# A change to a kernel

A Trainium2 kernel in raw Bass. Each change is traced through the code before it is run; then its result is given, and at the end why.

## The inputs

From the reference program:

~~~python
D_MODEL = 2048
BATCH = 1
SEQ = 256
DEPTH = 1
N_MIXERS = 4
GROUP_WIDTH = D_MODEL // N_MIXERS
N_HEADS_GLA = 4
N_HEADS_GDN = 4
N_POOL_GROUPS = 4
N_HEADS_FOX = 4
HEAD_DIM = GROUP_WIDTH // 4
GLA_KEY_DIM = HEAD_DIM // 2
GLA_GATE_RANK = 16
GLA_GATE_TAU = 16.0
GDN_CONV = 4
POOL_WINDOWS = (2, 4, 8, 16)
POOL_GROUP_DIM = GROUP_WIDTH // N_POOL_GROUPS
CHUNK = 64
FOX_BLOCK = 128
D_FF = 256 * int(math.ceil(8 * D_MODEL / 3 / 256))
FFN_CONV = 3
EPS = 1e-6
IN_SPLITS = (
    N_HEADS_GLA * GLA_KEY_DIM,
    N_HEADS_GLA * GLA_KEY_DIM,
    GROUP_WIDTH,
    GROUP_WIDTH,
    GLA_GATE_RANK,
    3 * GROUP_WIDTH,
    GROUP_WIDTH,
    N_HEADS_GDN,
    N_HEADS_GDN,
    GROUP_WIDTH,
    GROUP_WIDTH,
    GROUP_WIDTH,
    GROUP_WIDTH,
    N_HEADS_FOX,
)
IN_WIDTH = sum(IN_SPLITS)
SPLIT_IDX = tuple(sum(IN_SPLITS[:i + 1]) for i in range(len(IN_SPLITS) - 1))
HEAD_DIM_2 = 64
NSA_HEADS = 16
NSA_KV_HEADS = 2
NSA_HPG = NSA_HEADS // NSA_KV_HEADS
NEG = -1e30
def setup_inputs(seed=0):
    out = dict(first_inputs(seed))
    for name, value in second_inputs(seed + 1).items():
        if name != "x":
            out[name + "_2"] = value
    return out
def setup_inputs(seed=0):
    import zlib
    import numpy as np
    out = dict(_drawn_inputs(seed))
    spreads = {}
    factors = {'gla_w_lr': 3.4,
     'gla_b_lr': 8.0,
     'gla_norm': 4.491,
     'gdn_a_log': 6.163,
     'gdn_norm': 5.134,
     'pool_scale': 3.726,
     'fox_f_bias': 116.848,
     'ffn_conv_b': 8.0,
     'attn_norm_2': 7.218,
     'cmp_pos_k_2': 8.0,
     'sinks_2': 38.136,
     'ffn_norm_2': 41.7,
     'final_norm_2': 22.082,
     'cmp_pos_v_2': 8.0}
    for name, (base, spread) in spreads.items():
        noise = np.random.default_rng([zlib.crc32(name.encode()), seed]).standard_normal(out[name].shape)
        drawn = base * np.exp(spread * noise) if base else spread * noise
        out[name] = jnp.asarray(drawn.astype(out[name].dtype))
    for name, factor in factors.items():
        out[name] = (out[name] * factor).astype(out[name].dtype)
    return out
~~~

## The kernel

This version passes the check below. Parts that the changes do not touch are left out, as marked.

~~~python
from contextlib import ExitStack
import concourse.bass as bass
import numpy as np
from concourse import mybir
ALU = mybir.AluOpType
ACT = mybir.ActivationFunctionType
F32 = mybir.dt.float32
I32 = mybir.dt.int32
U32 = mybir.dt.uint32
X_AXIS = mybir.AxisListType.X
P = 128
T = 256
NT = T // P
D = 2048
KT = D // P
NB = 512
SLOTS = 4
KS = KT // SLOTS
HD = 128
DK = 64
CH = 64
# ... lines 22 to 34 left out
BLK = {}
_b = 0
for _n, _c in (("in1", 12), ("out1", 4), ("up", 22), ("down", 22), ("in2", 7), ("out2", 8), ("wq", 4)):
    BLK[_n] = _b
# ... lines 39 to 45 left out
VEC = {
# ... lines 47 to 54 left out
def tables():
# ... lines 56 to 58 left out
    cols = {}
# ... lines 60 to 69 left out
    row, col = i[:, None] % CH, np.arange(CH)[None, :]
# ... lines 71 to 95 left out
    at, off = {}, 0
    for name, c in cols.items():
        at[name] = (off, c.shape[1])
        off += c.shape[1]
    return at, np.concatenate([np.asarray(c, np.float32) for c in cols.values()], axis=1)
TAB_AT, TAB = tables()
# ... lines 102 to 114 stand in the diff
}
STEPS |= {f"load{s}": ((f"mod_slot{s}", 12 * 2 * 16), (f"row{s}", 0)) for s in range(4)}
STEPS |= {f"reuse{s}": ((name, n), (f"free{s}", 0)) for s, (name, n) in enumerate((
    ("pair_diff", 4), ("pair_exp", 4), ("pair_q", 4), ("pair_used", 4), ("inv_off", 5), ("inv_x", 10), ("inv_x_out", 10), ("inv_delta", 10)))}
STEPS |= {"reuse8": (("inv_new", 10), ("weights", 0))}
# ... lines 120 to 122 left out
        self.eng, self.at, self.own, self.n, self.turn = eng, at, own, {}, None
    def __call__(self, ins, name=None, wait=True):
# ... lines 125 to 131 left out
        self.per, self.turn, self.before = per, i, dict(self.n)
# ... lines 133 to 138 left out
def build(nc, a, out, scratch, shifted):
    ctx = ExitStack()
    sb = lambda n, s, d=F32: ctx.enter_context(nc.sbuf_tensor(n, s, d))
    sems = {}
    def sem(name):
        name = STEP_OF[name][0] if name in STEP_OF else name
        if name not in sems:
            sems[name] = ctx.enter_context(nc.semaphore(name))
        return sems[name]
    def at(name, n):
        return sem(name), n + STEP_OF[name][1] if name in STEP_OF else n
    tab = sb("tab", [P, TAB.shape[1]])
    tb = lambda name, w=None: tab[:, TAB_AT[name][0]:TAB_AT[name][0] + (w or TAB_AT[name][1])]
    ident = tb("ident")
# ... lines 153 to 155 left out
    vc = lambda name, k=0, n=1: vcols[:, VEC[name][0], VEC[name][1] + k:VEC[name][1] + k + n]
    small = sb("small", [P, 4 + 4 + 4 + 16])
    x = sb("x", [P, NT, D])
    ring = sb("ring", [P, SLOTS, KS, NB])
    hT = sb("hT", [P, KT, T])
    yT = sb("yT", [P, KT, T])
    xs = yT[:].rearrange("p k t -> p (k t)").rearrange("p (t d) -> p t d", t=NT)
# ... lines 163 to 166 left out
    stat = sb("stat", [P, 32])
    arena = sb("arena", [P, 12800])
    ps = ctx.enter_context(nc.psum_tensor("ps", [P, 8, NB], F32))
# ... lines 170 to 207 left out
    TURNS = [(FOX_Q, P, 2, "act"), (FOX_Q + 256, P, 2, "act"), (FOX_K, P, 2, "vec"), (FOX_K + 256, P, 2, "vec"),
# ... lines 209 to 229 left out
    DOWN_BANK = ({"P1": 4, "P2": 2, "P3": 0, "P4": 6, "P5": 5, "P6": 3, "P7": 1}, {"P1": 7, "P2": 4, "P3": 2, "P4": 3, "P5": 1, "P6": 5, "P7": 0})
    down_slot = lambda step: at(f"slot{step % SLOTS}", 16 * BLK["down"] + 32 * (step // SLOTS + 1))
    down_used = lambda steps: at("unit_used", DOWN_BASE + 2 * steps)
    PARTS = 7
# ... lines 234 to 245 left out
    PAIRS_K = KS // 2
# ... lines 247 to 254 left out
    up_p1 = vrows[:].rearrange("p a b -> p (a b)").rearrange("p (m n) -> p m n", m=2)
    up_slot_used = lambda q: at("unit_used", UP_BASE + q)
    up_in = lambda q: at(f"slot{q % SLOTS}", 16 * (BLK["up"] + q // SLOTS + 1))
    OUT2_HALF = KT // 2
    OUT2_STEPS = 2 * OUT2_HALF
    OUT2_BASE = SLOTS * BLK["out2"]
    OUT2_BANK = ({"P1": 0, "P2": 3, "P3": 4, "P4": 6, "P5": 1, "P6": 5, "P7": 2}, {"P1": 7, "P2": 0, "P3": 3, "P4": 5, "P5": 2, "P6": 1, "P7": 4})
    out2_slot = lambda step: at(f"slot{step % SLOTS}", 16 * BLK["out2"] + 32 * (step // SLOTS + 1))
    out2_used = lambda steps: at("unit_used", OUT2_BASE + 2 * steps)
    out2_t = lambda step, n: at("out2_sums", 4 * step + n + (1 if step >= 2 else 0) + (PARTS if step > OUT2_HALF else 0))
    out2_part = lambda half, n: at("out2_sums", 1 + 4 * (OUT2_HALF + 1 if half == 0 else OUT2_STEPS) + PARTS * half + n)
# ... lines 266 to 272 stand in the diff
    UNITS = [(t, br) for t in range(NT) for br in BRANCHES]
    NU = len(UNITS)
    at_unit = lambda i, past, u: i * NU + (past * NU + u)
    kv_head = lambda past, u: (past + u // NU) // 4
# ... lines 277 to 280 left out
    in2_cols = lambda pos: slice(NB * IN2[pos], min(NB * IN2[pos] + NB, W2))
# ... lines 282 to 291 left out
    HEADS, TOP = 8, 16
    PICKS = HEADS * TOP
    SIDES = 2 * HEADS
    peer = carve(arena[:], {"q": (2, 2, T), "score": (HEADS, 2, P), "sum": (1, TOP * TOP), "hot": (TOP, TOP), "val": (2, TOP), "at_f": (2, TOP),
                            "hi_f": (1, TOP), "lo_f": (1, TOP), "e1": (1, TOP), "e2": (1, TOP)})
    later = gates[:, 0, :].rearrange("p (c n) -> p c n", n=P)
# ... lines 298 to 301 left out
    EARLY = 4
# ... lines 303 to 313 left out
    wq_first = [near_rows[q].rearrange("p (k n) -> p k n", n=NB) for q in range(SLOTS)]
# ... lines 315 to 322 left out
    def _(sp):
# ... lines 324 to 326 left out
        def slot_load(view, u, s, first, cols, w, turn=0):
            if not first:
                sp.wait_ge(*at("unit_used", turn + (u + s - SLOTS + 1)))
            sp.dma_start(ring[:, s, :, 0:w], view[:, KS * s:KS * (s + 1), cols]).then_inc(sem(f"slot{s}"), 16)
# ... lines 331 to 350 left out
        def first_load(q, b):
            if q:
                sp.wait_ge(*at("unit_used", SLOTS * (q - 1) + b + 1))
            sp.dma_start(ring[:, b, :, 0:FIRST], w1v["w_in"][:, KS * q:KS * (q + 1), FIRST * b:FIRST * (b + 1)]).then_inc(sem(f"slot{b}"), 16)
        def in2_loads(first, end):
            for b in range(first, end):
                w = min(NB, W2 - NB * IN2[b])
                for q in range(SLOTS):
                    if b:
                        slot_load(w1v["w_in_2"], (BLK["in2"] + b) * SLOTS, q, False, in2_cols(b), w)
                    else:
                        sp.wait_ge(*down_used(DOWN_STEPS - SLOTS + q + 1))
                        sp.dma_start(ring[:, q, :, 0:w], w1v["w_in_2"][:, KS * IN2_ORDER[q]:KS * (IN2_ORDER[q] + 1), in2_cols(b)]).then_inc(sem(f"slot{q}"), 16)
# ... lines 364 to 375 left out
        sp.wait_ge(*at("unit_used", SLOTS * BLK["out1"]))
        load("mixer_w_in", w_lr, a["gla_w_lr"])
        load("mixer_w_in", pool["pw"], a["pool_w"].rearrange("g c d -> c g d"))
        def out1_load(u):
            b, part = OUT1[u]
            if u >= SLOTS:
                sp.wait_ge(*at("unit_used", SLOTS * BLK["out1"] + u - SLOTS + 1))
            sp.dma_start(ring[:, u % SLOTS, :, :], w1v["w_out"][:, KS * part:KS * (part + 1), NB * b:NB * (b + 1)]).then_inc(sem(f"slot{u % SLOTS}"), 16)
# ... lines 384 to 387 left out
        for half in range(2):
# ... lines 389 to 400 left out
        for step in range(DOWN_STEPS):
# ... lines 402 to 422 left out
        for step in range(OUT2_STEPS):
# ... lines 424 to 451 left out
    def _(pool_eng):
        def mod_load(cols, j):
            pool_eng.dma_start(mod["ring"][:, j % 4], w_mod[:, 2 * j:2 * j + 2, cols]).then_inc(sem(f"mod_slot{j % 4}"), 16)
# ... lines 455 to 502 left out
        def scaled(i, past, u):
# ... lines 504 to 536 left out
    def _(act):
        link = Chain(act, at, "act_chain")
# ... lines 539 to 541 left out
        def norm(n, scaled=True, summed=False):
            for t in range(0 if summed else NT):
                act.activation(xs[:, t], x[:, t], ACT.Square, accum_out=stat[:, t:t + 1]).then_inc(sem("squares"), 1)
            act.wait_ge(*at("mean_sq", n + 1))
            act.activation(stat[:, 4:6], stat[:, 2:4], ACT.Sqrt).then_inc(sem("root"), 1)
            if not scaled:
                return
            act.wait_ge(*at("squares", 2 * n + 2))
            act.wait_ge(*at("rstd", n + 1))
            act.activation(xs[:, 1], x[:, 1], ACT.Copy, scale=stat[:, 7:8]).then_inc(sem("xs_act"), 1)
# ... lines 552 to 558 left out
                ins.then_inc(sem("hT_act"), 1)
        def raw_cols(n, g, bank, scale, quarter=None):
            act.wait_ge(*at("hT_turned", 16 + 4 * (n - 2) + g + 1))
            for k in range(KS):
                f = KS * (g if quarter is None else quarter) + k
                ins = act.activation(hT[:, f, :], ps[:, bank + k // 2, T * (k % 2):T * (k % 2 + 1)], ACT.Copy, scale=scale[:, f:f + 1])
            ins.then_inc(sem("hT_act"), 1)
# ... lines 566 to 594 left out
            ins.then_inc(sem("hT_act"), 1)
# ... lines 596 to 616 left out
        for h in range(4):
            for t in range(NT):
                part = fox["logit"][:, h, (0, P)[t]:(P, 3 * P)[t]]
# ... lines 620 to 722 left out
        def residual_evac(blk, ev):
            for i in range(4):
                if i:
                    act.wait_ge(*at("added", i))
# ... lines 727 to 729 left out
                act.wait_ge(*at("unit_used", SLOTS * blk + OUT1_LAST[i][1]))
                act.copy(ffn["y"][:, 0, :], ps[:, OUT1_BANK(i), :]).then_inc(sem("evac_act"), 1)
        act.wait_ge(*at("mix_out", 4))
        residual_evac(BLK["out1"], EVB["out1"])
        act.wait_ge(*at("x_done", 1))
        part_square(3).then_inc(sem("squares"), 2)
        norm(1, summed=True)
        norm_cols(1, mod_col[:, 48:64], mod_col[:, 32:48])
        act.wait_ge(*at("ffn_credit", 1))
        def first_product(i, m):
            act.wait_ge(*at("unit_used", i * 8 + SLOTS * (BLK["up"] + m + 1)))
            act.copy(up_p1[:, m], up_ps(m, UP_PLACE["P1"], 1)).then_inc(sem("up_p1"), 1)
        def conv_group(i):
            first_product(i, 0)
            act.wait_ge(*at("gate_free", i + 2))
            act.wait_ge(*at("act_out", i + 1))
# ... lines 746 to 750 left out
            if i is LAST_GROUP:
                for q in range(2, 4):
                    act.wait_ge(*at("gate_sum", q + 1))
                    act.copy(gate_pairs[:, q], ps[:, 2 * q - 4:2 * q - 2, :]).then_inc(sem("gate_out"), 1)
# ... lines 755 to 759 left out
        for half in range(2):
            act.wait_ge(*down_used(HALF_K * (half + 1)))
            act.copy(corner[:, 0], ps[:, DOWN_BANK[half]["P1"], :]).then_inc(sem("down_p1"), 1)
        for g in range(4):
            raw_cols(2, g, IN2_TURN[g], vc("attn_norm", 0, 16), IN2_ORDER[g])
        act.wait_ge(*at("x_done", 5))
        norm(2, scaled=False)
        act.wait_ge(*at("x_done", 6))
        norm(3, scaled=False)
        act.wait_ge(*at("xs_vec", 3))
        def in2_evac(pos):
            act.wait_ge(*at("unit_used", SLOTS * (BLK["in2"] + pos + 1)))
            cols = in2_cols(pos)
            act.activation(p2[:, 0, cols], ps[:, 2 * (pos % 2), 0:cols.stop - cols.start], ACT.Copy, scale=stat[:, 8:9]).then_inc(sem("evac_act"), 1)
# ... lines 774 to 786 left out
        def softmax_exp(i, past, u):
# ... lines 788 to 792 left out
            for h in range(2):
                ins = act.activation(hyb["p"][:, u % 4, h, 0:n], ps[:, u % 4, T * h:T * h + n], ACT.Exp, bias=hst["least"][:, u % NU, h:h + 1], scale=-1.0,
                                     accum_out=hst["sum"][:, u % NU, h:h + 1])
# ... lines 796 to 801 left out
        def turned_out(i, past, u, more):
# ... lines 803 to 809 left out
            act.copy(hyb["pT"][0:r, u % 2, 0:n, :], ps[0:r, 4 + u % 2, 0:P * n].rearrange("p (a b) -> p a b", b=P)).then_inc(sem("att_pT"), 1)
# ... lines 811 to 818 left out
        def attended(i, past, k, u):
            act.wait_ge(*at("att_pv", at_unit(i, past, u + 2)))
            act.copy(yT[:, bass.ds(i + (past + 8 * k), 1), :], ps[:, 6 + k, 0:T].unsqueeze(1)).then_inc(sem("att_out"), 1)
# ... lines 822 to 829 left out
        with act.Fori(0, 6) as i:
            head_pair(i, 1)
        head_pair(0, 7, False)
        for k in range(2):
# ... lines 834 to 850 stand in the diff
                act.wait_ge(*at("x_done", 8 + 2 * t + half))
# ... lines 852 to 872 stand in the diff
        best_exp(1)
        for g in range(GS):
            act.wait_ge(*at("h_done", g + 1))
            h = peer["h"][:, 0, TOP * g:TOP * (g + 1)]
            act.activation(h, h, ACT.Gelu_apprx_tanh).then_inc(sem("h_gelu"), 1)
            act.wait_ge(*at("weights", g + 1))
            if g:
                act.wait_ge(*v_added(g - 1))
            for j, r in enumerate(by_pe(g)):
                act.activation(diag[:, j, :], ident, ACT.Copy, scale=peer["weight"][:, 0, TOP * g + r:TOP * g + r + 1]).then_inc(sem("diag_out"), 1)
            if g == HEADS + 1:
# ... lines 884 to 891 left out
    def _(pe):
        pe.wait_ge(*at("tab_in", 32))
        pe.matmul(ps[0:32, 6, 0:384], rel[:], tb("bucket")[0:32, :], start=True, stop=True).then_inc(sem("bias_rows_ps"), 1)
        flat_acc = mod["acc"].rearrange("p a b -> p (a b)")
        def mod_sums(used, first, n, dst, fresh):
# ... lines 897 to 899 left out
            ins.then_inc(sem("mod_sum"), 1)
        def norm_turn(n):
            pe.wait_ge(*at("xs_vec", n + 1))
            pe.wait_ge(*at("xs_act", n + 1))
            for g in range(8):
                if g >= 4:
                    pe.wait_ge(sem("hT_vec" if g % 2 else "hT_act"), n * 4 + (g - 4) // 2 + 1)
# ... lines 907 to 911 left out
            pe.wait_ge(*at("hT_act", n * 4 + 4))
            pe.wait_ge(*at("hT_vec", n * 4 + 4))
        def raw_turn(n, g, bank):
            for k in range(KS):
                for t in range(NT):
                    f = KS * g + k
                    ins = pe.transpose(ps[:, bank + k // 2, T * (k % 2) + P * t:T * (k % 2) + P * (t + 1)], x[:, t, P * f:P * (f + 1)], ident)
            ins.then_inc(sem("hT_turned"), 1)
        def project(lhs, blk, ev, n, tail, by_vec=True, begin=None, order=range(SLOTS)):
            def one(i, step, b, w, between=None):
# ... lines 922 to 924 left out
                for s in range(SLOTS):
# ... lines 926 to 932 left out
                    ins.then_inc(sem("unit_used"), 1)
# ... lines 934 to 959 left out
        ins.then_inc(sem("vec_T"), 1)
# ... lines 961 to 963 left out
        for q in range(SLOTS):
            mod_sums((q + 1) * MOD_UNITS, 8 * q, 8, ps[:, 7, FIRST + 8 * q:FIRST + 8 * q + 8], q == 0)
            pe.wait_ge(*at("hT_act", q + 1))
            pe.wait_ge(*at("hT_vec", q + 1))
            for b in range(SLOTS):
# ... lines 969 to 973 left out
                ins.then_inc(sem("unit_used"), 1)
        project(hT, BLK["in1"] + SLOTS, EVB["in1"] + SLOTS, 7, W1 - SLOTS * FIRST - 7 * NB, by_vec=False)
        def turn(g, banks=4):
            col, w, tiles, _ = TURNS[g]
# ... lines 978 to 1000 left out
        for h in range(4):
            bank = (4, 7)[h % 2]
# ... lines 1003 to 1007 left out
        def fox_values(h):
            bank = (4, 7)[h % 2]
# ... lines 1010 to 1044 left out
        def out1_unit(u, bank, start=False, stop=False):
# ... lines 1046 to 1050 left out
            ins.then_inc(sem("unit_used"), 1)
# ... lines 1052 to 1061 left out
                    ins.then_inc(sem("unit_used"), 1)
# ... lines 1063 to 1138 left out
            ins.then_inc(sem("gate_sum"), 1)
# ... lines 1140 to 1144 left out
        ins.then_inc(sem("qk_sum"), 1)
# ... lines 1146 to 1156 left out
        ins.then_inc(sem("gdn_rows"), 1)
# ... lines 1158 to 1164 left out
        ins.then_inc(sem("gdn_kk"), 1)
# ... lines 1166 to 1168 left out
        ins.then_inc(sem("k_turned"), 1)
        for n in range(8):
            ins = pe.transpose(ps[:, 2 + n // 4, P * (n % 4):P * (n % 4 + 1)], gdn["conv"][:, 8 + n % 4, tok(n)], ident)
        ins.then_inc(sem("v_turned"), 1)
# ... lines 1173 to 1175 left out
        ins.then_inc(sem("inv_turned"), 1)
# ... lines 1177 to 1274 left out
                    product("P3", summed("S4", 4), h(1, 1)).then_inc(sem("unit_used"), 1)
# ... lines 1276 to 1281 left out
                ins.then_inc(sem("gate_sum"), 1)
# ... lines 1283 to 1287 left out
        def down_step(step):
            half, k = divmod(step, HALF_K)
            bank, b, t = DOWN_BANK[half], ring[:, step % SLOTS], t_of[:, step % 2]
# ... lines 1291 to 1330 left out
            ins.then_inc(sem("unit_used"), 2)
        for step in range(DOWN_STEPS):
# ... lines 1333 to 1389 left out
        def score(i, past, u):
# ... lines 1391 to 1463 left out
        def out2_step(step):
            half, k = divmod(step, OUT2_HALF)
            bank, b, t = OUT2_BANK[half], ring[:, step % SLOTS], out2["t"][:, step % 2]
# ... lines 1467 to 1469 left out
            def p4():
                pe.wait_ge(*out2_t(step, 4))
                if first:
                    pe.wait_ge(*out2_part(0, 2))
# ... lines 1474 to 1485 left out
            if first:
                pe.wait_ge(*out2_part(0, 1))
# ... lines 1488 to 1491 left out
            if first:
                pe.wait_ge(*out2_part(0, 3))
            product("P5", out2["s1"][:, k, :], t[:, 0, :])
            pe.wait_ge(*out2_t(step, 2))
            if first:
                pe.wait_ge(*out2_part(0, 5))
            product("P7", out2["s3"][:, k, :], t[:, 2, :])
            pe.wait_ge(*out2_t(step, 3))
            if first:
                pe.wait_ge(*out2_part(0, 6))
            ins = product("P6", out2["s2"][:, k, :], t[:, 1, :])
# ... lines 1503 to 1568 stand in the diff
                pe.wait_ge(*at("diag_out", DIAGS[g] + j + 1))
                pe.wait_ge(*row_in(n))
                for b in range(4):
                    ins = pe.matmul(ps[:, 4 * t + b, :], diag[:, j, :], row_slots[n % ROWS][:, NB * b:NB * (b + 1)],
                                    start=(h == 0 and j == 0), stop=(h == HEADS - 1 and r == by_pe(g)[-1]))
                ins.then_inc(sem(f"free{n % ROWS}"), 1)
            if EARLY + g < HEADS:
                ask_head(EARLY + g, False)
    @block.vector
    def _(vec):
        link = Chain(vec, at, "vec_chain")
        vec.memset(stat[:, 14:15], 0.0).then_inc(sem("evac_vec"), 2 + EVB["out1"])
        vec.memset(stat[:, 15:16], 0.0).then_inc(sem("evac_act"), 2)
        vec.memset(stat[:, 30:31], EPS).then_inc(sem("eps_in"), 1)
        def norm_mean(n):
            vec.wait_ge(*at("squares", 2 * n + 2))
            vec.tensor_scalar(stat[:, 2:4], stat[:, 0:2], 1.0 / D, EPS, ALU.mult, ALU.add).then_inc(sem("mean_sq"), 1)
        def norm(n, scaled=True):
            if n == 1:
                vec.wait_ge(*at("squares", 4))
                link(vec.tensor_reduce(stat[:, 0:2], part_sq.rearrange("p (t i) -> p t i", t=NT), X_AXIS, ALU.add))
            if n:
                norm_mean(n)
            vec.wait_ge(*at("root", n + 1))
            vec.reciprocal(stat[:, 6:8], stat[:, 4:6]).then_inc(sem("rstd"), 1)
            vec.wait_ge(*at("rstd", n + 1))
            if scaled:
                vec.tensor_scalar(xs[:, 0], x[:, 0], stat[:, 6:7], None, ALU.mult).then_inc(sem("xs_vec"), 1)
        def norm_cols(n, scale, shift):
            for g in range(1, 8, 2):
                vec.wait_ge(*at("hT_turned", n * 8 + g + 1))
                for k in range(2):
                    f = 2 * g + k
                    bank = ps[:, g % 4, T * k:T * (k + 1)]
# ... lines 1603 to 1607 left out
        def evac(blk, n, dst, tail, scale):
            def one(turn, cols, b, w):
                vec.wait_ge(*at("unit_used", turn + SLOTS * (blk + b + 1)))
                vec.tensor_scalar(dst[:, 1, cols], ps[:, 2 * (b % 2) + 1, 0:w], scale, None, ALU.mult).then_inc(sem("evac_vec"), 1)
# ... lines 1612 to 1621 left out
        def mod_unit(block, j, to, fresh, ring_of, turn=0):
# ... lines 1623 to 1636 left out
        def mod_finish(n, cols, sums, bias, weight):
            vec.wait_ge(*at("mod_sum", n))
            link(vec.tensor_tensor(cols, sums, bias, ALU.add))
            link(vec.scalar_tensor_tensor(out=cols[:, 1], in0=cols[:, 1], scalar=1.0, in1=weight, op0=ALU.add, op1=ALU.mult), "mod_cols")
        two = lambda v: v.rearrange("p (g k) -> p g k", g=2)
        for q in range(SLOTS):
# ... lines 1643 to 1649 left out
            if q == 0:
                vec.wait_ge(*at("vcols", 2))
                vec.memset(ps[:, 7, FIRST:NB], 0.0).then_inc(sem("sums_zero"), 1)
                vec.wait_ge(*at("bias_rows_ps", 1))
# ... lines 1654 to 1671 left out
        link(vec.scalar_tensor_tensor(out=fox["e"], in0=fox["z"], scalar=-1.0, in1=fox["z"], op0=ALU.mult, op1=ALU.max), "abs_z")
# ... lines 1673 to 1678 left out
        link(vec.scalar_tensor_tensor(out=fox["z"], in0=fox["z"], scalar=0.0, in1=fox["l"], op0=ALU.min, op1=ALU.subtract), "fox_lf")
# ... lines 1680 to 1689 left out
        for h in range(4):
            bank = (4, 7)[h % 2]
# ... lines 1692 to 1720 left out
        link(vec.scalar_tensor_tensor(out=gla["e"], in0=gla["z"], scalar=-1.0, in1=gla["z"], op0=ALU.mult, op1=ALU.max), "abs_z")
        vec.wait_ge(*at("ln_z", 2))
        link(vec.scalar_tensor_tensor(out=gla["z"], in0=gla["z"], scalar=0.0, in1=gla["e"], op0=ALU.min, op1=ALU.subtract))
# ... lines 1724 to 1756 left out
        link(vec.scalar_tensor_tensor(out=scale2, in0=scale2, scalar=1.0, in1=vc("norm_ffn", 0, KT), op0=ALU.add, op1=ALU.mult), "mod_cols")
# ... lines 1758 to 1800 left out
        def head_norm(m, sq, gate, norm, y0):
            vec.wait_ge(*at("o_root", m + 1))
            for j in range(2):
                y, two = yT[:, y0 + j:y0 + j + 3:2, :], lambda v: v.rearrange("p (h t) -> p h t", h=2)
# ... lines 1805 to 1814 left out
        link(vec.scalar_tensor_tensor(out=gdn["e"], in0=gdn["z"], scalar=-1.0, in1=gdn["z"], op0=ALU.mult, op1=ALU.max), "abs_z")
# ... lines 1816 to 1824 left out
        link(vec.scalar_tensor_tensor(out=gdn["z"], in0=gdn["z"], scalar=0.0, in1=gdn["g"], op0=ALU.max, op1=ALU.add))
        vec.wait_ge(*at("gdn_alog", 1))
        link(vec.scalar_tensor_tensor(out=by_tile(gsm("g")), in0=by_tile(gsm("z")), scalar=-1.0,
                                      in1=gdn["decay"].to_broadcast([P, NT, 4]), op0=ALU.mult, op1=ALU.mult), "gdn_g")
# ... lines 1829 to 1848 left out
        link(vec.scalar_tensor_tensor(out=q4, in0=q4, scalar=HD ** -0.5, in1=gdn["sq"][:, 0:4, :], op0=ALU.mult, op1=ALU.mult), "qk_norm")
# ... lines 1850 to 1933 left out
                link(vec.tensor_tensor(x[:, 0, r], x[:, 0, r], y, ALU.add), "added")
# ... lines 1935 to 1948 left out
        def token_sums(q):
# ... lines 1950 to 1952 left out
            to = lambda n: h_of[n][:, PAIRS_K * q:PAIRS_K * (q + 1), :]
# ... lines 1954 to 1965 left out
        vec.memset(stat[:, 25:26], 0.0).then_inc(sem("act_out"), 1)
        two_f = lambda v: v.rearrange("p (f t) -> p f t", f=2)
        four_f = lambda v: v.rearrange("p (f t) -> p f t", f=4)
        def product_sums(n):
# ... lines 1970 to 1973 left out
            vec.tensor_tensor(raw[:, 0:2, 0:P], p1, two_f(up_ps(m, UP_PLACE["P2"], 1)), ALU.add)
            link(vec.tensor_tensor(raw[:, 2:4, 0:P], p1, two_f(up_ps(m, UP_PLACE["P6"], 1)), ALU.add))
            twice_u2 = raw[:, 2:4, 0:P].unsqueeze(1).to_broadcast([P, 2, 2, P])
            to = raw[:, :, P:T].rearrange("p (h f) t -> p h f t", h=2)
            link(vec.tensor_tensor(to, twice_u2, four_f(up_ps(m, UP_PLACE["P5"], 2)).rearrange("p (h f) t -> p h f t", h=2), ALU.add))
            link(vec.tensor_tensor(raw[:, 2:4, 0:P], raw[:, 2:4, P:T], two_f(up_ps(m, UP_PLACE["P4"], 1)), ALU.subtract))
            link(vec.tensor_tensor(raw[:, :, P:T], raw[:, :, P:T], four_f(up_ps(m, UP_PLACE["P3"], 2)), ALU.add), ("gate_free", "up_free")[m], wait=False)
# ... lines 1981 to 2035 left out
        def parts(half):
            bank = DOWN_BANK[half]
# ... lines 2038 to 2056 left out
                link(vec.tensor_tensor(xr, xr, pair, ALU.add), "x_done")
        right_sums(0)
        right_sums(1)
        for step in range(2, DOWN_STEPS):
# ... lines 2061 to 2070 left out
        norm(2, scaled=False)
# ... lines 2072 to 2077 left out
        norm(3, scaled=False)
# ... lines 2079 to 2180 left out
        def out2_left(lo, hi, name=None):
# ... lines 2182 to 2186 left out
            link(vec.tensor_tensor(s2, s1, a11, ALU.subtract))
            link(vec.tensor_tensor(s4, a12, s2, ALU.subtract), name)
        corner2 = out2["corner"]
        def out2_part_sum(half, to, left, name, op=ALU.add):
            link(vec.tensor_tensor(corner2[:, to], corner2[:, left], ps[:, OUT2_BANK[half][name], :], op), "out2_sums")
        def out2_ready(half):
            vec.wait_ge(*out2_used(OUT2_HALF * (half + 1)))
            vec.wait_ge(*at("out2_p1", half + 1))
        def out2_first_parts():
            out2_ready(0)
            for to, left, name, op in ((1, 0, "P2", ALU.add), (0, 0, "P6", ALU.add), (3, 0, "P7", ALU.add), (2, 0, "P5", ALU.add), (2, 2, "P3", ALU.add), (4, 3, "P5", ALU.add), (3, 3, "P4", ALU.subtract)):
                out2_part_sum(0, to, left, name, op)
# ... lines 2199 to 2208 stand in the diff
        out2_left(0, 2, "out2_sums")
        out2_left(2, OUT2_HALF)
        for step in range(2, OUT2_STEPS):
            if step == OUT2_HALF + 1:
                out2_first_parts()
            out2_right(step)
            if step == 4:
                vec.wait_ge(*at("keys_turned", 1))
                link(vec.tensor_copy(peer["keysT"], ps[:, 7, 0:2 * P].rearrange("p (s n) -> p s n", s=2)), "keys_out")
# ... lines 2218 to 2231 stand in the diff
                for c in range(n):
                    ins = vec.max(out=values(c)[:, r], in_=scores(c))
                link(ins)
                for c in range(n):
                    ins = vec.max_index(out=places(c)[:, r], in_max=values(c)[:, r], in_values=scores(c))
# ... lines 2237 to 2241 left out
        def choose_sides(g):
            t, h = g // HEADS, g % HEADS
            vec.wait_ge(*at("later_out" if t else "score_out", h + 1))
# ... lines 2245 to 2262 left out
            link(vec.tensor_tensor(peer["weight"][:, 0, TOP * g:TOP * (g + 1)], best, best[:, 0:1].to_broadcast([P, TOP]), ALU.subtract), "best_shift")
        def dot_row(g, r):
# ... lines 2265 to 2267 left out
            vec.tensor_tensor_reduce(slot, slot, xs[:, g // HEADS], 1.0, 0.0, ALU.mult, ALU.add, peer["h16"][:, 0, r:r + 1]).then_inc(sem(f"free{n % ROWS}"), 1)
        def dots_done(g):
            vec.wait_ge(*row_free(U_ROW(g, TOP - 1)))
# ... lines 2271 to 2274 left out
            link(vec.scalar_tensor_tensor(out=x[:, t], in0=row_slots[n % ROWS], scalar=peer["weight"][:, 0, TOP * g + r:TOP * g + r + 1], in1=x[:, t],
                                          op0=ALU.mult, op1=ALU.add))
            vec.sem_inc(sem(f"free{n % ROWS}"), 1)
        def weigh(g):
            total = peer["total"][:, 0, g:g + 1]
            w = peer["weight"][:, 0, TOP * g:TOP * (g + 1)]
            vec.wait_ge(*at("best_exp", g + 1))
# ... lines 2282 to 2284 left out
        def join(t):
            vec.wait_ge(*v_added(HEADS * (t + 1) - 1))
            for half in range(2):
                cols = slice(D // 2 * half, D // 2 * (half + 1))
                link(vec.tensor_tensor(x[:, t, cols], x[:, t, cols], ps[:, 4 * t + 2 * half:4 * t + 2 * half + 2, :].rearrange("p a b -> p (a b)"), ALU.add), "x_done")
        def last_mean(t):
            vec.wait_ge(*at("squares", 12 + 2 * t))
            vec.tensor_tensor(stat[:, 2 + t:3 + t], stat[:, 2 + t:3 + t], stat[:, t:t + 1], ALU.add).then_inc(sem("mean_sq"), 1)
        def last_norm(t):
            vec.wait_ge(*at("norm_in", 48))
            vec.wait_ge(*at("root", 6 + t))
            link(vec.reciprocal(stat[:, 6 + t:7 + t], stat[:, 4 + t:5 + t]))
            for half in range(2):
                cols = slice(D // 2 * half, D // 2 * (half + 1))
                link(vec.scalar_tensor_tensor(out=x[:, t, cols], in0=x[:, t, cols], scalar=stat[:, 6 + t:7 + t], in1=out_gain[:, cols], op0=ALU.mult, op1=ALU.mult), "out_row")
        for s in range(3):
# ... lines 2301 to 2306 stand in the diff
        link(ins)
        vec.sem_inc(sem("free7"), 1)
        vec.wait_ge(*at("unit_used", SLOTS * (BLK["wq"] + 1)))
        for s in range(3, 7):
# ... lines 2311 to 2368 left out
~~~

## The check

Each version is built for the chip and then run in the instruction-level simulator with its race detector on. The run must end, and the outputs must be finite and agree with the reference within bounds. A version can fail by a data race, a semaphore race, a deadlock, NaN or inf, wrong values, a read of memory that it has not written, or a refusal by the build. The simulator fills memory that was never written with NaN and refuses most reads of bytes that still belong to an earlier tile.

## Change 1, to the kernel above

~~~diff
--- before.py
+++ after.py
@@ -102,13 +102,13 @@
 STEPS = {
     "fox_vec": (("fox_lf", 1), ("fox_cum_out", 1), ("fox_logit", 4), ("fox_max", 1), ("fox_p", 2), ("w_sums", 0)),
     "gla_vec": (("gla_z_out", 1), ("gla_b", 1), ("gla_kd", 1), ("gla_ke", 1), ("gate_conv", 0)),
-    "gla_act": (("gla_eb", 1), ("gla_ekd", 1), ("gla_gate", 1), ("up_p1", 0)),
-    "gdn_pe": (("qk_sum", 1), ("gdn_cum", 1), ("gdn_rows", 1), ("gdn_kk", 1), ("k_turned", 1), ("v_turned", 1), ("inv_turned", 1)),
+    "gla_act": (("gla_eb", 1), ("gla_ekd", 1), ("gla_gate", 1), ("up_p1", 2 * 11), ("wq_cols", 0)),
+    "gdn_pe": (("qk_sum", 1), ("gdn_cum", 1), ("gdn_rows", 1), ("gdn_kk", 1), ("k_turned", 1), ("v_turned", 1), ("inv_turned", 1), ("wq_first", 0)),
     "gdn_act": (("gdn_alog", 1), ("conv0", 1), ("conv_silu", 1), ("qk_sq", 1), ("gdn_gate", 1), ("gdn_beta", 1), ("qk_ln", 1), ("qk_root", 1), ("gdn_ecum", 1),
                 ("gdn_erows", 1), ("gdn_dT", 1), ("gdn_fac", 1), ("k_scaled", 1), ("inv_out", 1)),
     "gdn_vec": (("gdn_g", 1), ("conv_sum", 1), ("out1_part0", 1), ("gdn_cum_out", 1), ("out1_part1", 1), ("qk_norm", 2), ("gdn_rows_out", 1), ("kb_out", 2),
-                ("gdn_diff", 1), ("gdn_bg", 1), ("attn_out", 1), ("h_sums", 16), ("act_out", 0)),
-    "start_pe": (("bias_rows_ps", 1), ("vec_T", 1), ("mod_sum", 6), ("gate_sum", 4)),
+                ("gdn_diff", 1), ("gdn_bg", 1), ("attn_out", 1), ("h_sums", 16), ("act_out", 1 + 11), ("x0_done", 0)),
+    "start_pe": (("bias_rows_ps", 1), ("vec_T", 1), ("mod_sum", 6), ("gate_sum", 4), ("wq_turned", 0)),
     "late_loads": (("cmp_w_in", 16 * 6), ("wq_in", 0)),
     "start_act": (("cond", 1), ("vcols", 2), ("gate_out", 4), ("down_p1", 2), ("out2_p1", 2)),
     "seven_vec": (("down_sums", 1 + 4 * 44 + 14), ("out2_sums", 0)),
@@ -266,7 +266,9 @@
     y_of = lambda k, t: yT[:, k, P * t:P * (t + 1)]
     out2 = carve(arena[:], {"t": (2, 4, NB), "s1": (OUT2_HALF, P), "s2": (OUT2_HALF, P), "s3": (OUT2_HALF, P), "s4": (OUT2_HALF, P), "corner": (5, NB)})
     WQ_ORDER = (0, 2, 1, 3)
-    WQ_TURN = (6, 0, 6, 0)
+    WQ_TURN = ((6, 6, 7, 0), (1, 2, 3, 0))
+    WQ_FIRST = ((0, 0), (1, 0), (0, 1), (1, 1))
+    WQ_FIRST_BANK = (6, 7, 4, 5)
     IN2_ORDER = (0, 2, 1, 3)
     IN2_TURN = (6, 4, 2, 6)
     BRANCHES = ("slc", "win", "cmp", "ban")
@@ -834,17 +836,25 @@
             attended(0, 7, k, NU - 2 + k)
         act.wait_ge(*at("att_out", 17))
         act.dma_start(peer["keys"], a["peer_subkeys_2"].rearrange("s n d -> n s d")).then_inc(sem("keys_in"), 16)
-        for half in range(2):
+        def wq_cols(t, i):
+            act.wait_ge(*at("wq_turned", 4 * t + i + 1))
+            for k in range(KS):
+                f = KS * WQ_ORDER[i] + k
+                ins = act.activation(hT[:, f, P * t:P * (t + 1)], ps[:, WQ_TURN[t][i], P * k:P * (k + 1)], ACT.Copy, scale=vc("ffn_norm2", f))
+            ins.then_inc(sem("wq_cols"), 1)
+        def out2_first_product(half):
             act.wait_ge(*out2_used(OUT2_HALF * (half + 1)))
             act.copy(out2["corner"][:, 0], ps[:, OUT2_BANK[half]["P1"], :]).then_inc(sem("out2_p1"), 1)
-        for g in range(4):
-            raw_cols(3, g, WQ_TURN[g], vc("ffn_norm2", 0, 16), WQ_ORDER[g])
-        act.wait_ge(*at("x_done", 7))
-        norm(4, scaled=False)
+        out2_first_product(0)
+        wq_cols(0, 0)
+        wq_cols(0, 1)
+        out2_first_product(1)
+        wq_cols(0, 2)
+        wq_cols(0, 3)
         def best_exp(g):
             act.wait_ge(*at("best_shift", g + 1))
-            w = peer["weight"][:, 0, TOP * g:TOP * (g + 1)]
-            act.activation(w, w, ACT.Exp, accum_out=peer["total"][:, 0, g:g + 1]).then_inc(sem("best_exp"), 1)
+            t, w = g // HEADS, peer["weight"][:, 0, TOP * g:TOP * (g + 1)]
+            act.activation(w, w, ACT.Exp, scale=stat[:, 6 + t:7 + t], accum_out=peer["total"][:, 0, g:g + 1]).then_inc(sem("best_exp"), 1)
         def last_norm(t):
             for half in range(2):
                 cols = slice(D // 2 * half, D // 2 * (half + 1))
@@ -852,21 +862,38 @@
                 act.activation(xs[:, t, cols], x[:, t, cols], ACT.Square, accum_out=stat[:, 2 * half + t:2 * half + t + 1]).then_inc(sem("squares"), 1)
             act.wait_ge(*at("mean_sq", 6 + t))
             act.activation(stat[:, 4 + t:5 + t], stat[:, 2 + t:3 + t], ACT.Sqrt, scale=1.0 / D, bias=stat[:, 30:31]).then_inc(sem("root"), 1)
+        def take_first(i):
+            (h, t), bank = WQ_FIRST[i], WQ_FIRST_BANK[i]
+            two = lambda cols: ps[:, bank, cols].rearrange("p (s n) -> p s n", s=2)
+            act.wait_ge(*at("wq_first", i + 1))
+            act.copy(peer["q"][:, h, :, P * t:P * (t + 1)], two(slice(0, T))).then_inc(sem("wq_out"), 1)
+            act.wait_ge(*at("keys_scored", i + 1))
+            act.copy(later[:, 2 * h:2 * h + 2, :] if t else peer["score"][:, h], two(slice(T, 2 * T))).then_inc(sem("later_out" if t else "score_out"), 1)
         def take_head(h):
             if h % 2:
                 act.wait_ge(*at("unit_used", SLOTS * (BLK["wq"] + h // 2 + 1)))
             else:
-                act.wait_ge(*at("wq_even", h // 2 + 1))
+                act.wait_ge(*at("wq_even", h // 2))
             pair = 4 + 2 * (h % 2)
             act.copy(peer["q"][:, h % 2], ps[:, pair:pair + 2, 0:T]).then_inc(sem("wq_out"), 1)
-            act.wait_ge(*at("keys_scored", h + 1))
-            if h == 0:
-                act.wait_ge(*at("rstd", 5))
+            act.wait_ge(*at("keys_scored", h + 3))
             scored = ps[:, pair:pair + 2, T:2 * T].rearrange("p t (s n) -> p t s n", s=2)
-            act.activation(peer["score"][:, h], scored[:, 0], ACT.Copy, scale=stat[:, 6:7]).then_inc(sem("score_out"), 1)
-            act.activation(later[:, 2 * h:2 * h + 2, :], scored[:, 1], ACT.Copy, scale=stat[:, 7:8]).then_inc(sem("later_out"), 1)
-        take_head(0)
-        take_head(1)
+            act.copy(peer["score"][:, h], scored[:, 0]).then_inc(sem("score_out"), 1)
+            act.copy(later[:, 2 * h:2 * h + 2, :], scored[:, 1]).then_inc(sem("later_out"), 1)
+        take_first(0)
+        wq_cols(1, 0)
+        wq_cols(1, 1)
+        for t in range(NT):
+            act.wait_ge(*(at("x_done", 7) if t else at("x0_done", 2)))
+            act.activation(xs[:, t], x[:, t], ACT.Square, accum_out=stat[:, t:t + 1]).then_inc(sem("squares"), 1)
+        wq_cols(1, 2)
+        wq_cols(1, 3)
+        take_first(1)
+        act.wait_ge(*at("mean_sq", 5))
+        act.activation(stat[:, 4:6], stat[:, 2:4], ACT.Sqrt).then_inc(sem("root"), 1)
+        take_first(2)
+        take_first(3)
+        act.wait_ge(*at("rstd", 5))
         best_exp(0)
         for h in range(2, EARLY):
             take_head(h)
@@ -1503,66 +1530,107 @@
             if not first:
                 ins = p4()
             ins.then_inc(sem("unit_used"), 2)
+        def wq_turn(t, i):
+            for k in range(KS):
+                f = KS * WQ_ORDER[i] + k
+                ins = pe.transpose(ps[:, WQ_TURN[t][i], P * k:P * (k + 1)], x[:, t, P * f:P * (f + 1)], ident)
+            ins.then_inc(sem("wq_turned"), 1)
         for step in range(OUT2_STEPS):
             if step == 2:
                 pe.wait_ge(*at("keys_in", 16))
                 for side in range(2):
                     ins = pe.transpose(ps[:, 7, P * side:P * (side + 1)], peer["keys"][:, side, :], ident)
                 ins.then_inc(sem("keys_turned"), 1)
+            if step == 12:
+                pe.wait_ge(*at("added", 5))
+                pe.wait_ge(*out2_part(0, PARTS))
+                wq_turn(0, 0)
+            if step == 14:
+                pe.wait_ge(*at("wq_cols", 1))
+                wq_turn(0, 1)
             out2_step(step)
-        pe.wait_ge(*at("added", 6))
-        pe.wait_ge(*out2_part(0, PARTS))
+        def ask_first(i, s):
+            (h, t), bank = WQ_FIRST[i], WQ_FIRST_BANK[i]
+            pe.wait_ge(*at("wq_cols", 4 * t + s + 1))
+            for k in range(KS):
+                for f in range(2):
+                    col = P * (2 * h + f)
+                    ins = pe.matmul(ps[:, bank, P * f:P * (f + 1)], wq_first[s][:, k, col:col + P], hT[:, KS * WQ_ORDER[s] + k, P * t:P * (t + 1)],
+                                    start=(s == k == f == 0), stop=(s == SLOTS - 1 and k == KS - 1), skip_group_check=True)
+            if i == len(WQ_FIRST) - 1:
+                ins.then_inc(sem("unit_used"), 1)
+            elif s == SLOTS - 1:
+                ins.then_inc(sem("wq_first"), 1)
+        def score_first(i):
+            (h, t), bank = WQ_FIRST[i], WQ_FIRST_BANK[i]
+            pe.wait_ge(*at("wq_out", i + 1))
+            for side in range(2):
+                ins = pe.matmul(ps[:, bank, T + P * side:T + P * (side + 1)], peer["q"][:, h, side, P * t:P * (t + 1)], peer["keysT"][:, side, :], start=True, stop=True)
+            ins.then_inc(sem("keys_scored"), 1)
+        pe.wait_ge(*at("wq_in", 16 * SLOTS))
+        ask_first(0, 0)
+        pe.wait_ge(*at("x0_done", 1))
         pe.wait_ge(*at("out2_p1", 2))
-        raw_turn(3, WQ_ORDER[0], WQ_TURN[0])
-        pe.wait_ge(*out2_part(1, 2))
-        raw_turn(3, WQ_ORDER[1], WQ_TURN[1])
-        pe.wait_ge(*out2_part(1, 4))
+        wq_turn(0, 2)
+        ask_first(0, 1)
+        pe.wait_ge(*at("x0_done", 2))
+        pe.wait_ge(*out2_part(1, 1))
+        wq_turn(0, 3)
+        ask_first(0, 2)
+        ask_first(0, 3)
+        pe.wait_ge(*out2_part(1, PARTS))
+        wq_turn(1, 0)
+        wq_turn(1, 1)
+        score_first(0)
+        for s in range(SLOTS):
+            ask_first(1, s)
+        pe.wait_ge(*at("x_done", 7))
+        wq_turn(1, 2)
+        wq_turn(1, 3)
+        score_first(1)
+        for s in range(SLOTS):
+            ask_first(2, s)
+        ask_first(3, 0)
+        score_first(2)
+        for s in range(1, SLOTS):
+            ask_first(3, s)
         def score_head(h):
-            pe.wait_ge(*at("wq_out", h + 1))
+            pe.wait_ge(*at("wq_out", h + 3))
             for t in range(NT):
                 for side in range(2):
                     ins = pe.matmul(ps[:, 4 + 2 * (h % 2) + t, T + P * side:T + P * (side + 1)], peer["q"][:, h % 2, side, P * t:P * (t + 1)], peer["keysT"][:, side, :],
                                     start=True, stop=True)
             ins.then_inc(sem("keys_scored"), 1)
         def ask_head(h, more):
-            if h == 1:
-                pe.wait_ge(*at("hT_act", 16))
-                score_head(0)
-            if h >= 2:
-                pe.wait_ge(*at("wq_out", h - 1))
+            if h == 2:
+                pe.wait_ge(*at("later_out", 1))
+                score_first(3)
+                pe.wait_ge(*at("later_out", 2))
+            else:
+                pe.wait_ge(*at("wq_out", h + 1))
                 pe.wait_ge(*at("later_out", h - 1))
             for s in range(SLOTS):
-                if h == 0:
-                    if s in (1, 2):
-                        pe.wait_ge(*at("added", 6 + s))
-                        pe.wait_ge(*at("hT_act", 12 + s))
-                        raw_turn(3, WQ_ORDER[1 + s], WQ_TURN[1 + s])
-                    pe.wait_ge(*at("hT_act", 12 + s + 1))
-                quarter = WQ_ORDER[s] if h < 2 else s
-                if h == 0 and s == 0:
-                    pe.wait_ge(*at("wq_in", 16 * SLOTS))
-                if h % 2 == 0 and h:
+                if h % 2 == 0:
                     pe.wait_ge(*at(f"slot{s}", 16 * (BLK["wq"] + h // 2)))
-                weights = wq_first[s] if h < 2 else ring[:, s]
                 for k in range(KS):
                     for f in range(2):
                         col = P * (2 * (h % 2) + f)
-                        ins = pe.matmul(ps[:, 4 + 2 * (h % 2) + f, 0:T], weights[:, k, col:col + P], hT[:, KS * quarter + k, :],
+                        ins = pe.matmul(ps[:, 4 + 2 * (h % 2) + f, 0:T], ring[:, s, k, col:col + P], hT[:, KS * s + k, :],
                                         start=(s == 0 and k == 0), stop=(s == SLOTS - 1 and k == KS - 1))
                 if h % 2:
                     ins.then_inc(sem("unit_used"), 1)
                 elif s == SLOTS - 1:
                     ins.then_inc(sem("wq_even"), 1)
-                if s == 0 and 1 < h < EARLY:
+                if s == 0 and h == 3:
                     score_head(h - 1)
             if not more:
                 score_head(h)
-        for h in range(EARLY):
+        for h in range(2, EARLY):
             ask_head(h, h + 1 < EARLY)
         for g in range(GS):
             t, h = g // HEADS, g % HEADS
             if g == HEADS:
-                pe.wait_ge(*at("wq_out", HEADS))
+                pe.wait_ge(*at("wq_out", HEADS + 2))
                 pe.wait_ge(*at("later_out", HEADS))
             for j, r in enumerate(by_pe(g)):
                 n = V_ROW(g, r)
@@ -2199,10 +2267,9 @@
         def out2_add(t):
             xr = pairs(x[:, t, :], 0)
             link(vec.tensor_tensor(xr, xr, corner2[:, 1 + 2 * t:3 + 2 * t, :], ALU.add), "added")
-        def out2_block(c, upper, lower):
+        def out2_tile(t, c, part, name=None):
             r = slice(NB * c, NB * (c + 1))
-            link(vec.tensor_tensor(x[:, 0, r], x[:, 0, r], corner2[:, upper], ALU.add))
-            link(vec.tensor_tensor(x[:, 1, r], x[:, 1, r], corner2[:, lower], ALU.add), "added")
+            link(vec.tensor_tensor(x[:, t, r], x[:, t, r], corner2[:, part], ALU.add), name)
         out2_right(0)
         out2_right(1)
         vec.wait_ge(*at("att_out", 17))
@@ -2218,14 +2285,15 @@
             if OUT2_HALF < step <= OUT2_HALF + 2:
                 out2_add(step - OUT2_HALF - 1)
         out2_ready(1)
-        for to, left, name, op in ((1, 0, "P2", ALU.add), (0, 0, "P6", ALU.add), (3, 0, "P7", ALU.add), (4, 3, "P4", ALU.subtract)):
+        out2_part_sum(1, 1, 0, "P2")
+        out2_tile(0, 1, 1, "x0_done")
+        for to, left, name, op in ((0, 0, "P6", ALU.add), (2, 0, "P5", ALU.add), (2, 2, "P3", ALU.add)):
             out2_part_sum(1, to, left, name, op)
-        out2_block(1, 1, 4)
-        for to, left, name, op in ((2, 0, "P5", ALU.add), (3, 3, "P5", ALU.add), (2, 2, "P3", ALU.add)):
+        out2_tile(0, 3, 2, "x0_done")
+        for to, left, name, op in ((3, 0, "P7", ALU.add), (4, 3, "P4", ALU.subtract), (3, 3, "P5", ALU.add)):
             out2_part_sum(1, to, left, name, op)
-        out2_block(3, 2, 3)
-        link(vec.memset(stat[:, 22:23], 0.0), "x_done")
-        norm(4, scaled=False)
+        out2_tile(1, 1, 4)
+        out2_tile(1, 3, 3, "x_done")
         def top16(n, scores, values, places):
             for half in range(2):
                 r = slice(8 * half, 8 * half + 8)
@@ -2301,6 +2369,7 @@
             vec.sem_inc(sem(f"free{s}"), 1)
         choose_sides(0)
         choose_sums(0)
+        norm(4, scaled=False)
         vec.wait_ge(*at("norm_in", 32))
         for t in range(NT):
             ins = vec.scalar_tensor_tensor(out=xs[:, t], in0=x[:, t], scalar=stat[:, 6 + t:7 + t], in1=ask_gain, op0=ALU.mult, op1=ALU.mult)
~~~

### Trace

1. The hunks in order.
- `STEPS`: new counters `wq_cols` (on `gla_act`), `wq_first` (`gdn_pe`), `x0_done` (`gdn_vec`) and `wq_turned` (`start_pe`), with totals given to `up_p1` and `act_out`.
- Constants: `WQ_TURN` is now a bank per tile and quarter, ((6,6,7,0),(1,2,3,0)). `WQ_FIRST` and `WQ_FIRST_BANK = (6, 7, 4, 5)` are added.
- ScalarE: `wq_cols`, `out2_first_product` and `take_first` are added. Score scaling moves into `best_exp`. Squares and root are placed between the takes.
- TensorE: `wq_turn` runs inside the out2 loop at steps 12 and 14. `ask_first` and `score_first` are added, and `ask_head` starts at 2.
- VectorE: `out2_tile` replaces `out2_block`, the half-1 part sums are reordered, and `norm(4)` moves after `choose_sums(0)`.

2. Counter offsets. `wq_turned` follows 1+1+6+4 = 12. `wq_cols` follows `up_p1` at 22, two for each group of 11. `x0_done` follows `act_out` at 1+11. Each new name is last in its list, and each has one incrementing engine. No count on the printed lines disagrees.

3. Half-1 sums on VectorE. The old result was c1 = c0+P2, c0' = c0+P6, c3 = c0'+P7, c4 = c3-P4, c2 = c0'+P5+P3, c3 += P5. The new order gives c1, c0', c2 = c0'+P5+P3, c3 = c0'+P7, c4 = c3-P4, c3 += P5. The tiles take (0,block 1)=c1, (0,block 3)=c2, (1,1)=c4 and (1,3)=c3, the same pairs as the old blocks. There are seven part sums, so `out2_part(1, PARTS)` is reached. The last tile increments `x_done`, replacing the memset's count 7.

4. Is x ready at each transpose? `wq_turn(0,0)` and `(0,1)` read blocks 0 and 2 after `added` 5; the old code waited for 6 after two `out2_add` calls, so 5 is tile 0. `wq_turn(0,2)` reads block 1 after `x0_done` 1, and `wq_turn(0,3)` reads block 3 after `x0_done` 2. `wq_turn(1,0)` and `(1,1)` follow `out2_part(1, PARTS)`, which VectorE issues after its linked add for tile 1. `wq_turn(1,2)` and `(1,3)` follow `x_done` 7. The body of `Chain` is left out, but these links take its default wait.

5. Banks of the transposes. Half 1 of out2 uses banks 7,0,3,5,2,1,4, so bank 6 is free once half 0's P4 is read, which `out2_part(0, PARTS)` covers before step 12. Bank 7 (P1) is read by `out2_p1` 2, awaited before `wq_turn(0,2)`. Bank 0 (P2) is covered by `out2_part(1, 1)`. Banks 1, 2 and 3 come after all seven parts. Bank 0 is reused by `wq_turn(1,3)` after `ask_first(0,3)` has waited for `wq_cols` 4. At step 14, `wq_turn(0,1)` overwrites bank 6 after `pe.wait_ge(*at("wq_cols", 1))`, so the first read there is finished.

6. Who still reads bank 6 when `ask_first(0, 0)` writes it? `WQ_TURN[0]` puts both i=0 and i=1 in bank 6, and `WQ_FIRST_BANK[0]` is 6 too. The sequence on TensorE is:
- step 14: wait `wq_cols` 1, `wq_turn(0, 1)` writes bank 6 columns 0..511, `wq_turned` becomes 2;
- `out2_step(14)`, `out2_step(15)`;
- `pe.wait_ge(*at("wq_in", 16 * SLOTS))`;
- `ask_first(0, 0)`: `pe.wait_ge(*at("wq_cols", 4 * t + s + 1))` with t=0, s=0, hence `wq_cols` 1 again, and then matmuls into `ps[:, 6, 0:256]`.

On ScalarE, `wq_cols(0, 1)` waits for `wq_turned` 2, then reads `ps[:, 6, 0:128]` through `ps[:, 6, 384:512]` in four activations and only then raises `wq_cols` to 2. The matmul's wait is already met by the earlier quarter.

7. Could another path order them? `wq_in` counts weight-load DMAs, which know nothing of this read. The printed waits of `out2_step` are on `out2_t`, `out2_part(0, n)` and the like, raised by VectorE. VectorE's only wait on ScalarE in this span is `out2_p1` 1, and ScalarE raises that before `wq_cols(0, 0)`. `out2_p1` 2, which would imply that `wq_cols(0, 1)` is issued, is awaited only after `ask_first(0, 0)`. Left-out lines of `out2_step` are unchanged and cannot name the new counter. The first wait that covers the read is `wq_cols` 2 in `ask_first(0, 1)`, after four k-trips of writes are already issued.

8. Does it matter that the two out2 steps take time? They delay the matmul on a typical schedule, but order nothing if ScalarE is late. The Trainium skill's PSUM page says that TensorE writing and ScalarE reading one bank × quadrant at the same time is an error, and that such accesses need a semaphore guard by bank. The two here also share columns 0..255, so the bytes themselves are unordered.

9. The other first products. Bank 7 for i=1: its transpose was read by `wq_cols` 3, awaited in `ask_first(0, 2)`. Banks 4 and 5 are past out2 by `out2_part(1, PARTS)`. With one start at s=k=f=0, the bank's bits are cleared and f=1 overwrites where clear, as the PSUM page describes. Each `score_first` waits for its `wq_out`, after its product group.

10. Counts and hang check. `unit_used` receives four increments from `ask_first(3, s)`. `wq_even` starts at head 2, matched by `h // 2`. Head 2 is `wq_out` 5 and `keys_scored` 5, matched by h+3. `ask_head(2)` waits for `later_out` 1, given by `take_first(2)`, before `score_first(3)`, so no cycle arises. VectorE's `norm(4)` needs `root` 5, which ScalarE gives after `take_first(1)`, before waiting for `rstd` 5. `best_exp(0)` needs `best_shift` 1, which VectorE's earlier `choose_sums` gives.

11. `peer["q"]` and `peer["score"]` lie on arena floats 0..3071, inside out2's `t` (0..4095). `take_first(0)` waits for `wq_first` 1, behind every out2 matmul on TensorE's in-order stream, so that overlap is closed. Using the unscaled scores is sound: a positive per-token scale keeps the order, and `best_exp` applies it.

12. Weighing: values, counts and progress hold on the printed lines. The one open place is bank 6, where the first product is ordered only after quarter 0's evacuation and not after quarter 1's. A race detector that works by ordering should report it, whatever the timing. The forecast is a data race there.

Verdict before the run: it fails with a data race (chance of passing: 12 in 100).

### Result

The version failed with a data race.

~~~text
PsumBankConflict: PSUM bank conflict (core 0): PE WRITE(ps) and the earlier Activation READ(ps) both use PSUM bank 6, partitions 0-31, and nothing orders them: the earlier instruction is Activation instruction #550 and engine PE is only synchronized with Activation instructions through #546.
Prior Instruction I-3712 : ACT Activation out=[dt.float32@hT_set+2816:[[4096, 128], [1, 128]]] in=[dt.float32@ps_set+3456:[[4096, 128], [1, 128]], 0, dt.float32@vcols_set+59:[[512, 128], [1, 1]], 0] func=ActivationFunctionType.Copy  update:S[gla_act]++1
Current Instruction I-7748 :  PE Matmult wait:S[gla_act]>=26 out=[dt.float32@ps_set+3072:[[4096, 128], [1, 128]]] in=[dt.float32@hT_set:[[4096, 128], [1, 128]], dt.float32@proj_set:[[11320, 128], [1, 128]]] start_tensor_calc=True stop_tensor_calc=False tile_size=(128, 128) tile_position=(0, 0) 
~~~

## Trying a fix

Step 6 found this fault. The printed wait `S[gla_act]>=26` is `wq_cols` 1 (offset 25). The Activation READ at 3456 is bank 6, column 384, into `hT` block 11: the last read of `wq_cols(0, 1)`, #550. #546 ends `wq_cols(0, 0)`. The matmul needs `wq_cols` 2.

~~~diff
--- before.py
+++ after.py
@@ -1569,4 +1569,5 @@
             ins.then_inc(sem("keys_scored"), 1)
         pe.wait_ge(*at("wq_in", 16 * SLOTS))
+        pe.wait_ge(*at("wq_cols", 2))
         ask_first(0, 0)
         pe.wait_ge(*at("x0_done", 1))
~~~

`wq_cols` 2 is raised by the fourth activation of `wq_cols(0, 1)`, so all reads of bank 6 precede `ask_first(0, 0)`. ScalarE reaches it on `wq_turned` 2 from step 14, before `out2_first_product(1)`, so no cycle arises. No count moves. Banks 7, 4 and 5 and the head waits recount cleanly. The risk left is a second fault that the first stop hid, perhaps over left-out buffers or counters. Chance of passing: 80 in 100.

The patched version deadlocked.

~~~text
DeadlockException: Deadlock detected!
simulate(): machine quiescent with 26 timeline(s) still parked — deadlock:
  core 0 I-1045: parked on SemWait { wait: SyncWait { sync_type: semaphore, id: 146, ant_name: Some("reuse0"), wait_mode: sem_ge_imm, wait_value: Some(8), wait_reg: None }, receive_overhead_ns: 8 }
  core 0 I-12692: parked on SemWait { wait: SyncWait { sync_type: semaphore, id: 213, ant_name: Some("score_out"), wait_mode: sem_ge_imm, wait_value: Some(3), wait_reg: None }, receive_overhead_ns: 7 }
  core 0 I-12693: parked on DeviceAcquire { device: Engine { engine: DVE, component: WAIT_STAGE }, role: OTHER, parts: DeviceParts { mask: 65535, mode: 0 } }
  core 0 I-12695: parked on DeviceAcquire { device: Engine { engine: DVE, component: WAIT_STAGE }, role: OTHER, parts: DeviceParts { mask: 65535, mode: 0 } }
[cut]
~~~

### A second try, on top of the first

The race on bank 6 is gone, and a deadlock it hid now shows, one that step 10 missed. The DVE wait for `score_out` 3 needs ScalarE's `take_head(2)`, the third raiser after `take_first(0)` and `take_first(1)`. ScalarE stands earlier, in `take_first(3)`, at `wq_first` 4. `ask_first` raises `wq_first` only for i = 0, 1 and 2, three times; for i = 3 its first branch raises `unit_used` once per quarter instead. TensorE then waits in `score_first(3)` for `wq_out` 4, so `wq_even` never rises. `reuse0` is likely a consequence; the message is cut. The repair must make `take_first(3)` wait for the count that `ask_first(3, 3)` gives, `SLOTS * (BLK["wq"] + 1)`. The increments stay, since VectorE awaits that same total.

~~~diff
--- before.py
+++ after.py
@@ -866,5 +866,8 @@
             (h, t), bank = WQ_FIRST[i], WQ_FIRST_BANK[i]
             two = lambda cols: ps[:, bank, cols].rearrange("p (s n) -> p s n", s=2)
-            act.wait_ge(*at("wq_first", i + 1))
+            if i == len(WQ_FIRST) - 1:
+                act.wait_ge(*at("unit_used", SLOTS * (BLK["wq"] + 1)))
+            else:
+                act.wait_ge(*at("wq_first", i + 1))
             act.copy(peer["q"][:, h, :, P * t:P * (t + 1)], two(slice(0, T))).then_inc(sem("wq_out"), 1)
             act.wait_ge(*at("keys_scored", i + 1))
~~~

`ask_first(3, s)` brings `unit_used` to exactly this total, after its last matmul. Then `wq_out` 4, `keys_scored` 4, `later_out` 2 and `wq_even` 1 follow in turn, and `take_head(2)` gives `score_out` 3. The next `unit_used` increment is in `ask_head(3)`, ordered after `wq_out` 4, so the new wait has no semaphore race. Recounted head waits match. What remains is a race or value fault in the tail that no run has reached yet. Chance of passing: 80 in 100.

The patched version passed the check.

The run confirms both hunks together: race and deadlock are gone. The printed part of the deadlock message shows VectorE's wait for `score_out` 3; that ScalarE stood at `wq_first` 4 was read from the printed code, and the passing run agrees with it. The first try's run had already shown its wait closing the race; the second hunk was not tested alone, and nothing was run on a chip. Both waits name the count that the code needs, so the faults are cured, giving up only the overlap of `ask_first(0, 0)` with the read of `wq_cols(0, 1)`. "Banks 7, 4 and 5 and the head waits recount cleanly" left out `take_first(3)`.

## Why change 1 failed

Two rules decide the case. A PSUM bank that is refilled may be written again only behind a wait that is ordered after its last evacuation, such as a wait for the count which that evacuation raises; an earlier evacuation's count says nothing of it. Before the change, head 0 was summed in banks 4 and 5, away from the transposes, and head 1, which uses banks 6 and 7, first waited for `hT_act` 16, the count of all evacuations.

The second rule is that a wait can ask only for as many increments as are raised. The change split the last trip of `ask_first` off to `unit_used`, while `take_first` kept one formula for all four. Before it, `take_head` already kept the two apart: odd heads waited for `unit_used`, even ones for `wq_even`.

A chip can be harmed by the first fault too: the Trainium skill's PSUM page calls a TensorE write beside a ScalarE read of one bank and quadrant a hardware error with wrong data. Whether they would overlap in time was not run.

The trace in hindsight. The forecast was right. Steps 6 and 7 decided it, and the message bears out their bank, wait and late read.

Step 2, "No count on the printed lines disagrees", is false: `take_first(3)` waits for `wq_first` 4, and `ask_first` gives 3.

Step 10, "so no cycle arises", passes over a hang that needs no cycle, only a count that is never reached. Step 12, "counts and progress hold", fails likewise, and with it "The one open place is bank 6". The race came first and hid the hang; the run of the first try showed it, and the patched version does not have it.

Step 7 rested partly on left-out lines of `out2_step` and of VectorE's loop; the result settles that doubt. Its sentence "The first wait that covers the read is `wq_cols` 2 in `ask_first(0, 1)`" is false: TensorE waits for `x0_done` 1 and `out2_p1` 2 before `wq_turn(0, 2)`, which is earlier, and ScalarE, working in order, raises `out2_p1` 2 after `wq_cols(0, 1)`. Those waits too come after the matmuls of `ask_first(0, 0)`, so the race stands.

To carry over. When one PSUM bank is refilled and then given to a new product, check that some wait before the product covers the last evacuation of that bank, by its own count or by a later one that implies it, and not only the first evacuation. When a loop's last trip raises a different semaphore, check every wait that still counts that trip.
